# A change to a kernel

A Trainium2 kernel in raw Bass. Each change is traced through the code before it is run; then its result is given, and at the end why.

## The inputs

From the reference program:

~~~python
D_MODEL = 2048
BATCH = 1
SEQ = 256
DEPTH = 2
HEAD_DIM = 128
MIX_WIDTH = 2048
Q_BLOCK = 128
ROPE_THETA = 10000.0
EPS = 1e-6
MASKED = -1e30
FORCED = 1e9
NSA_HEADS = 8
NSA_KV_GROUPS = 2
NSA_CMP_LEN = 32
NSA_CMP_STRIDE = 16
NSA_CMP_HIDDEN = 256
NSA_SEL_LEN = 64
NSA_SEL_TOPN = 16
NSA_WINDOW = 512
DIFF_HEADS = 4
DIFF_QK_DIM = 64
DIFF_V_DIM = 128
DSA_HEADS = 12
DSA_KV_HEADS = 4
IDX_HEADS = 16
IDX_DIM = 64
DSA_TOPK_MAX = 256
MEM_HEADS = 4
MEM_LEN = 256
EVEN_SPLITS = (
    NSA_HEADS * HEAD_DIM,
    6 * NSA_KV_GROUPS * HEAD_DIM,
    NSA_HEADS * 3,
    NSA_HEADS * HEAD_DIM,
    DIFF_HEADS * 2 * DIFF_QK_DIM,
    DIFF_HEADS * 2 * DIFF_QK_DIM,
    DIFF_HEADS * DIFF_V_DIM,
    DIFF_HEADS * DIFF_V_DIM,
    MEM_HEADS * HEAD_DIM,
    MEM_HEADS * HEAD_DIM,
)
EVEN_IN = sum(EVEN_SPLITS)
ODD_IN = sum(ODD_SPLITS)
N_MIXERS = 2
N_ATTN_LAYERS = (DEPTH + N_MIXERS - 1) // N_MIXERS
N_RNN_LAYERS = DEPTH // N_MIXERS
GRID_W = 64
N_KV_HEADS = 4
CONV_W = 4
def setup_inputs(seed=0):
    out = dict(first_inputs(seed))
    for name, value in second_inputs(seed + 1).items():
        if name != "x":
            out[name + "_2"] = value
    return out
def setup_inputs(seed=0):
    import zlib
    import numpy as np
    out = dict(_drawn_inputs(seed))
    spreads = {}
    factors = {'mem_norm_gain': 8.0,
     'mem_qk_gain': 8.0,
     'nsa_qk_gain': 8.0,
     'diff_qk_gain': 4.472,
     'diff_lambda': 5.586,
     'diff_subln_gain': 4.977,
     'dsa_qk_gain': 8.0,
     'norm_mix_2': 3.554,
     'norm_ffn_2': 2.804,
     'attn_q_gain_2': 8.0,
     'attn_k_gain_2': 8.0,
     'rnn_b_a_2': 49.386,
     'rnn_b_i_2': 36.29,
     'rnn_conv_b_2': 3.407}
    for name, (base, spread) in spreads.items():
        noise = np.random.default_rng([zlib.crc32(name.encode()), seed]).standard_normal(out[name].shape)
        drawn = base * np.exp(spread * noise) if base else spread * noise
        out[name] = __import__('jax').numpy.asarray(drawn.astype(out[name].dtype))
    for name, factor in factors.items():
        out[name] = (out[name] * factor).astype(out[name].dtype)
    return out
~~~

## The kernel

This version passes the check below. Parts that the changes do not touch are left out, as marked.

~~~python
import math
from contextlib import ExitStack
import numpy as np
import concourse.bass as bass
import concourse.mybir as mybir
F32 = mybir.dt.float32
F32R = mybir.dt.float32r
BF16 = mybir.dt.bfloat16
ACT = mybir.ActivationFunctionType
ALU = mybir.AluOpType
AX = mybir.AxisListType.X
P = 128
T = 256
MT = T // P
D = 2048
# ... lines 16 to 21 left out
DIFF_H, DIFF_D = 4, 64
# ... lines 23 to 31 left out
CHUNK = 512
RAW = 4
# ... lines 34 to 38 left out
EVEN = dict(q=0, kc=1024, vc=1280, ks=1536, vs=1792, kw=2048, vw=2304, g=2560, z=2584,
            bq=3608, bk=4120, bv=4632, bz=5144, mq=5656, mz=6168)
EVEN_IN = 6680
ODD = dict(q=0, k=1536, v=2048, iq=2560, ik=3584, iw=3648, z=3664, mq=5200, mz=5712)
# ... lines 43 to 55 left out
GROW = dict(mem=0, nsa=512, diff=1024, subln=1152, dsa=1280, aq=1536, ak=1664, lam=1792)
GROWS = 2048
GC_NORM, GC_MEM, GC_MIX, GC_FFN, GC_N = 0, 32, 48, 80, 112
RC_CONVW, RC_CONVB, RC_BA, RC_BI, RC_LAM, RC_N = 0, 64, 80, 112, 144, 176
CT = {}
# ... lines 61 to 93 left out
class Signal:
    def __init__(self, ctx, nc, name, step=1):
        self.sem = ctx.enter_context(nc.semaphore(name))
        self.base = 0
        self.step = step
    def at(self, n):
        return (self.base + n) * self.step
    def advance(self, n):
        self.base += n
    def mark(self):
        return Mark(self.sem, self.base, self.step)
class Mark:
    def __init__(self, sem, base, step):
        self.sem, self.base, self.step = sem, base, step
    def at(self, n):
        return (self.base + n) * self.step
class Chain:
    def __init__(self, ctx, nc, name):
        self.sem = ctx.enter_context(nc.semaphore(name))
        self.count = 0
# ... lines 114 to 119 left out
def build(nc, i, out):
    ctx = ExitStack()
    with ctx:
# ... lines 123 to 137 left out
        e.RAW = [take(f"weights{s}", [P, GRAN])[0] for s in range(RAW)]
        e.WH, w_off = [None] * HL, None
# ... lines 140 to 142 left out
        e.WL = [take(f"weights_lo{s}", [P, HALF], F32R)[0] for s in range(HL)]
        e.PR, p_off = take("proj", [P, MT, EVEN_IN])
# ... lines 145 to 183 left out
        e.PS = ctx.enter_context(nc.psum_tensor("psum", [P, 8, 512], F32))
# ... lines 185 to 264 left out
        e.s_rooted = Signal(ctx, nc, "s_rooted")
        e.s_scanned = Signal(ctx, nc, "s_scanned")
        e.s_summed = Signal(ctx, nc, "s_summed")
        e.s_gated = Signal(ctx, nc, "s_gated")
        e.s_gw = [Signal(ctx, nc, f"s_gate_weights{s}", 16) for s in range(2)]
# ... lines 270 to 275 stand in the diff
        e.s_gturned = Signal(ctx, nc, "s_gturned")
        e.s_gcopied = Signal(ctx, nc, "s_gcopied")
        e.s_mem = [Signal(ctx, nc, f"s_mem{q}", 16) for q in range(4)]
        e.s_x = [Signal(ctx, nc, f"s_x{q}", 16) for q in range(4)]
        e.s_rows = Signal(ctx, nc, "s_rows", 16)
        e.s_out = Signal(ctx, nc, "s_out", 16)
        e.v_chain, e.a_chain, e.p_chain = (Chain(ctx, nc, f"s_{n}_chain") for n in ("vector", "scalar", "pool"))
        e.gran = 0
        e.parity = 0
# ... lines 285 to 291 stand in the diff
                                                              (EVEN["mq"], EVEN["mz"], 512)], MIXED_LEAD))
        odd = Odd(e)
        flow.add(Gemm, evac="proj", prep=Norm(e, e.X[:], GC_NORM + KT, lead=CHUNK_LEAD), post=odd.heads, beside=odd)
        flow.add(Gemm, evac="resid", prep=LateGated(e, odd, [(ODD["q"], ODD["z"], 1536), (ODD["mq"], ODD["mz"], 512)]))
        gqa = Gqa(e)
        flow.add(Gemm, evac="proj", prep=Norm(e, e.X[:], GC_MIX, lead=CHUNK_LEAD), post=gqa.heads, beside=gqa)
        proj = flow.stages[-1]
        flow.add(Gemm, evac="resid", prep=GqaTurn(e, gqa, proj), beside=GqaLate(gqa, proj.granules), order=LATE_QUARTER)
        flow.add(FfnUp, prep=Norm(e, e.X[:], GC_FFN, lead=CHUNK_LEAD))
        flow.add(FfnDown)
        rnn = Recurrent(e)
        flow.add(Gemm, evac="xy", prep=Norm(e, e.X[:], GC_MIX + KT, lead=HALF_LEAD), beside=rnn)
        flow.add(Gemm, evac="resid", prep=RnnTurn(e, rnn))
        flow.add(FfnUp, prep=Norm(e, e.X[:], GC_FFN + KT, lead=CHUNK_LEAD))
        flow.add(FfnDown)
        flow.add(Store)
        flow.emit()
def plan(e):
# ... lines 310 to 322 left out
    kv = i["mem_w_kv"].rearrange("l (q k p) n -> l p q k n", p=P, k=4)
# ... lines 324 to 334 left out
def load(e, sp, g, dst, src, k=None):
# ... lines 336 to 339 left out
    sp.dma_start(dst, src).then_inc(e.s_load[slot].sem, 16)
# ... lines 341 to 357 left out
class Flow:
    def __init__(self, e):
        self.e, self.stages = e, []
    def add(self, kind, **args):
        prev = self.stages[-1] if self.stages else None
        stage = kind(self.e, prev, **args)
        if prev is not None:
            prev.next = stage
        self.stages.append(stage)
# ... lines 367 to 390 left out
class Stage:
    def __init__(self, e, prev, granules, prep=None):
        self.e, self.prev, self.next, self.prep = e, prev, None, prep
        self.g0, self.granules = e.gran, granules
        self.hi, self.lo, self.used = e.s_hi.mark(), e.s_lo.mark(), e.s_used.mark()
        self.load = [s.mark() for s in e.s_load]
        if prep is not None:
            prep.follow(prev)
        end_granules(e, granules)
    def fetched(self, j):
        return self.prev is None and isinstance(j, int) and j < 4
    def opening(self, j):
        return self.g0 == 0 and isinstance(j, int) and j == 0
    def split_hi(self, act, j, slot, rounds, n=GRAN):
        e = self.e
        if not self.opening(j):
            act.wait_ge(self.load[slot].sem, self.load[slot].at(rounds))
# ... lines 408 to 415 stand in the diff
            e.nc.scalar.activation(e.WH[(2 * slot + b) % HL][:, 0:n // 2], e.RAW[slot][:, b * n // 2:(b + 1) * n // 2],
                                   ACT.Copy).then_inc(self.hi.sem, 1)
    def split_lo(self, dve, j, slot, n=GRAN):
        e = self.e
        for b in range(2):
# ... lines 421 to 426 stand in the diff
    banked = True
    def before_load(self, sp, j):
        pass
    def pool(self, pool):
# ... lines 431 to 435 left out
class Gemm(Stage):
    def __init__(self, e, prev, evac, prep=None, post=None, beside=None, order=()):
        gm = e.queue.pop(0)
        self.beside = beside
        self.view = gm["view"]
        self.chunks = gm["chunks"]
        self.widths = [w for x, w in self.chunks]
        n = len(self.widths)
        super().__init__(e, prev, 4 * n, prep)
        self.kind, self.post, self.last = evac, post, n - 1
        self.order = list(order) + [(c, q) for c in range(n) for q in range(4) if (c, q) not in order]
        self.done = {c: j for j, (c, q) in enumerate(self.order)}
        self.behind = prev is not None and prev.banked
        self.first_bank = e.parity if self.behind else 0
        e.parity = (self.first_bank + n) % 2
        self.evac = e.s_evac.mark()
        e.s_evac.advance(n)
        if prep is not None:
            prep.end()
        if post is not None:
            post.end()
        if beside is not None:
            beside.end()
    def banks(self, c):
        at = 2 * ((self.first_bank + c) % 2)
        return slice(at, at + 2)
    def freed(self, c):
        return self.evac.sem, self.evac.at(self.last + c)
    def ready(self):
        return [(self.evac.sem, self.evac.at(q + 1)) for q in range(4)]
    def sync(self, sp):
        e = self.e
        for j, (c, q) in enumerate(self.order):
            w = self.widths[c]
            if self.prev is not None:
                self.prev.before_load(sp, j)
            if self.beside is not None:
# ... lines 473 to 479 stand in the diff
    def evacuate(self, eng, c):
        e, (x0, w) = self.e, self.chunks[c]
        eng.wait_ge(self.used.sem, self.used.at(2 * self.done[c] + 2))
        src = e.PS[:, self.banks(c), 0:w]
        if self.kind in ("proj", "xy", "kv"):
            if self.kind == "kv":
                dst = e.KV[:, c // 2][:, :, c % 2 * CHUNK:c % 2 * CHUNK + w]
            elif self.kind == "xy":
                dst = self.beside.tokens(c)
            else:
                dst = e.PR[:, :, x0:x0 + w]
# ... lines 491 to 494 left out
            else:
                runs = [(0, w, ACT.Gelu_apprx_tanh if self.kind == "xy" and c >= KT // 4 else ACT.Copy)]
            for lo, hi, func in runs:
                for m in range(MT):
                    ins = e.nc.scalar.activation(dst[:, m, lo:hi], src[:, m, lo:hi], func, scale=e.RS[:, m:m + 1])
# ... lines 500 to 511 left out
        prep, post = self.prep, self.post
# ... lines 513 to 531 left out
    def vector(self, dve):
        mine = self.kind == "resid"
        prep, post = self.prep, self.post
        for j, (c, q) in enumerate(self.order):
# ... lines 536 to 545 left out
            if self.beside is not None:
                self.beside.vector(dve, j)
# ... lines 548 to 551 left out
    def pool(self, pool):
        for part in (self.prep, self.beside, self.post):
            if part is not None:
                part.pool(pool)
    def tensor(self, pe):
        e, prep = self.e, self.prep
        if prep is not None:
            prep.before_tensor(pe)
        for j, (c, q) in enumerate(self.order):
            w, banks = self.widths[c], self.banks(c)
            if q == 0 and c >= 2:
                pe.wait_ge(self.evac.sem, self.evac.at(c - 1))
            elif q == 0 and self.behind:
                pe.wait_ge(*self.prev.freed(c))
# ... lines 566 to 575 stand in the diff
                            last = e.nc.tensor.matmul(e.PS[:, banks.start + m, 0:w], a, x, start=(kk == 0 and n == 0),
                                                      stop=(kk == KT - 1 and n == 2))
                last.then_inc(self.used.sem, 1)
                if b == 0 and j < 4 and prep is not None:
                    prep.mid_tensor(pe, j)
            if j < 4 and prep is not None:
                prep.after_tensor(pe, j)
            if self.beside is not None:
                self.beside.tensor(pe, j)
            if c == self.last and self.next is not None:
                self.next.prep.early_tensor(pe, q)
class First(Stage):
    banked = False
    def __init__(self, e, prev):
        super().__init__(e, prev, 0)
    def sync(self, sp):
        pass
    def before_load(self, sp, j):
# ... lines 594 to 600 stand in the diff
            sp.dma_start(e.CT[:, P:CT_N], i["consts"][:, P:CT_N]).then_inc(e.s_const.sem, 16)
        if j in (6, 8, 10, 12):
# ... lines 603 to 608 stand in the diff
        act.wait_ge(e.s_gturned.sem, e.s_gturned.at(1))
        e.nc.scalar.activation(e.GC[:, GC_MEM:GC_MEM + 16], e.PS[:, 3, 0:16], ACT.Copy).then_inc(e.s_gcopied.sem, 1)
        act.wait_ge(e.s_gcopied.sem, e.s_gcopied.at(1))
    def vector(self, dve):
# ... lines 613 to 618 left out
class Constants:
# ... lines 620 to 622 left out
    def __init__(self, e):
        i = e.i
        self.e = e
        flat = lambda a: a.rearrange("(a n) -> a n", a=1) if len(a.shape) == 1 else a.rearrange("(a j) n -> a (j n)", a=1)
        self.row_loads = [(GROW["mem"], flat(i["mem_qk_gain"].rearrange("l j n -> (l j) n"))), (GROW["nsa"], flat(i["nsa_qk_gain"][0])),
                          (GROW["diff"], flat(i["diff_qk_gain"][0])), (GROW["dsa"], flat(i["dsa_qk_gain"][0])),
                          (GROW["subln"], flat(i["diff_subln_gain"][0])), (GROW["aq"], flat(i["attn_q_gain_2"][0])),
                          (GROW["ak"], flat(i["attn_k_gain_2"][0])), (GROW["lam"], flat(i["diff_lambda"][0]))]
        self.used = e.s_used.mark()
        self.col_loads = [(16, 0, "norm_gain", 32), (GC_MIX, 0, "norm_mix_2", 32), (GC_FFN, 0, "norm_ffn_2", 32), (RC_CONVW, 1, "rnn_conv_w_2", 64), (RC_CONVB, 1, "rnn_conv_b_2", 16), (RC_BA, 1, "rnn_b_a_2", 32),
                          (0, 2, "rnn_b_i_2", 32), (32, 2, "rnn_lambda_2", 32)]
    def sync(self, sp, s):
        pass
    def pool(self, pool):
        e, i = self.e, self.e.i
        pool.wait_ge(self.used.sem, self.used.at(4))
        for at, t, name, n in self.col_loads:
            src = i[name]
            src = src.rearrange("a (k p) -> (a k) p", p=P) if len(src.shape) == 2 else src.rearrange("a l (k p) -> (a l k) p", p=P)
            if t == 0:
                pool.wait_ge(e.s_gturned.sem, e.s_gturned.at(1))
            pool.dma_start(e.ROWS[at:at + n, t, :], src).then_inc(e.s_cols.sem, 16)
        pool.dma_start(e.ROWS[64:128, 2, :], i["nsa_cmp_pos"][0].rearrange("j l d -> (j l) d")).then_inc(e.s_cols.sem, 16)
        pool.dma_start(e.W2[:], i["nsa_cmp_w2"][0].rearrange("j (i p) d -> p j i d", p=P)).then_inc(e.s_cols.sem, 16)
        for at, src in self.row_loads:
            pool.dma_start(e.G[:, at:at + src.shape[1]], src.to_broadcast([P, src.shape[1]])).then_inc(e.s_rows.sem, 16)
# ... lines 649 to 656 left out
    def scalar(self, act, s):
        e, nc = self.e, self.e.nc
        if s == self.COPY:
# ... lines 660 to 664 left out
            nc.scalar.activation(e.PET[:], e.PS[:, 5, 64:128], ACT.Copy).then_inc(e.s_gcopied.sem, 1)
# ... lines 666 to 690 left out
class Store(Stage):
    def __init__(self, e, prev):
        super().__init__(e, prev, 0)
        self.out, self.evac = e.s_out.mark(), prev.evac
        e.s_out.advance(4)
    def sync(self, sp):
        e = self.e
        dst = e.out[0].rearrange("(m p) d -> p m d", p=P)
        for part, (m, lo, hi) in enumerate(((slice(0, MT), 0, 2), (slice(0, 1), 2, 4), (slice(1, 2), 2, 3), (slice(1, 2), 3, 4))):
            cols = slice(lo * CHUNK, hi * CHUNK)
            sp.wait_ge(self.evac.sem, self.evac.at(part + 1))
            sp.dma_start(dst[:, m, cols], e.X[:, m, cols]).then_inc(self.out.sem, 16)
# ... lines 703 to 709 left out
class Lead:
    def __init__(self, banks, early_tensor, early_halves, late_tensor, late_halves, mid_tensor={}, before=()):
        self.banks, self.mid_tensor, self.before = banks, mid_tensor, before
        self.early_tensor, self.early_halves = early_tensor, early_halves
        self.late_tensor, self.late_halves = late_tensor, late_halves
CHUNK_LEAD = Lead((4, 5, 6, 7, 4, 5, 6, 7), {0: 0, 1: 1, 2: 2}, {2: 0, 3: 1}, {1: 3}, {0: 2, 3: 3})
STREAM = Lead((4, 5, 6, 7, 4, 5, 6, 7), {}, {}, {0: 2, 1: 3}, {2: 2, 3: 3}, {0: 1}, (0, 1))
MIXED_LEAD = Lead((4, 5, 6, 7, 4, 5, 6, 7), {1: 0, 2: 1, 3: 2}, {3: 0}, {1: 3}, {0: 1, 1: 2, 3: 3})
HALF_LEAD = Lead((6, 7, 6, 7, 4, 5, 6, 7), {}, {}, {0: 2, 1: 3}, {0: 0, 1: 1, 2: 2, 3: 3})
class Turn:
    gain = None
    def __init__(self, e, tile, lead=None):
        self.e, self.tile, self.lead = e, tile, lead
        self.banks = tuple(range(8)) if lead is None else lead.banks
        self.turned, self.ahi, self.alo = e.s_turned.mark(), e.s_ahi.mark(), e.s_alo.mark()
        self.final = None
# ... lines 726 to 728 left out
    def ready(self, pe, k):
# ... lines 730 to 747 left out
        elif 0 in self.lead.before:
            self.turn(pe, 0)
    def mid_tensor(self, pe, q):
        if self.lead is not None and q in self.lead.mid_tensor:
            self.turn(pe, self.lead.mid_tensor[q])
    def after_tensor(self, pe, q):
        if self.lead is not None and q in self.lead.late_tensor:
            self.turn(pe, self.lead.late_tensor[q])
    def early_tensor(self, pe, q):
# ... lines 757 to 762 left out
        if self.lead is not None and q in self.lead.late_halves:
# ... lines 764 to 771 left out
        if self.lead is not None and q in self.lead.late_halves:
# ... lines 773 to 778 left out
    def turn_hi(self, act, q, parts=(0, 1)):
        e = self.e
        for b in (2 * q + part for part in parts):
            act.wait_ge(self.turned.sem, self.turned.at(b + 1))
            src = e.PS[:, self.banks[b], :]
            if self.gain is None:
                ins = e.nc.scalar.activation(e.AH[:, 2 * b:2 * b + 2, :].rearrange("p k t -> p (k t)"), src, ACT.Copy)
            else:
                for k in (2 * b, 2 * b + 1):
                    ins = e.nc.scalar.activation(e.AH[:, k, :], src[:, (k % 2) * T:(k % 2 + 1) * T], ACT.Copy,
                                                 scale=e.GC[:, self.gain + k:self.gain + k + 1])
            ins.then_inc(self.ahi.sem, 1)
    def turn_lo(self, dve, q, parts=(0, 1)):
        e = self.e
        for b in (2 * q + part for part in parts):
            dve.wait_ge(self.ahi.sem, self.ahi.at(b + 1))
            src = e.PS[:, self.banks[b], :]
            if self.gain is None:
                ins = e.nc.vector.tensor_tensor(e.AL[:, 2 * b:2 * b + 2, :].rearrange("p k t -> p (k t)"), src,
                                                e.AH[:, 2 * b:2 * b + 2, :].bitcast(F32).rearrange("p k t -> p (k t)"), ALU.subtract)
            else:
                for k in (2 * b, 2 * b + 1):
                    ins = e.nc.vector.scalar_tensor_tensor(e.AL[:, k, :], src[:, (k % 2) * T:(k % 2 + 1) * T],
                                                           e.GC[:, self.gain + k:self.gain + k + 1], e.AH[:, k, :].bitcast(F32),
                                                           ALU.mult, ALU.subtract)
            ins.then_inc(self.alo.sem, 1)
    def end(self):
# ... lines 806 to 825 stand in the diff
            m = q - 2
            if m:
                act.wait_ge(self.square.sem, self.square.at(m))
            e.nc.scalar.activation(e.JUNK[:, 0, :], self.src[:, m, :], ACT.Square, accum_out=self.ss[:, m:m + 1]).then_inc(self.square.sem, 1)
        if q == 3:
            act.wait_ge(self.mean.sem, self.mean.at(1))
            e.nc.scalar.activation(self.rt, self.ms, ACT.Sqrt).then_inc(self.root.sem, 1)
    def after_lo(self, dve, q):
        super().after_lo(dve, q)
        e = self.e
        if q == 3:
            dve.wait_ge(self.square.sem, self.square.at(MT))
            e.nc.vector.tensor_scalar(self.ms, self.ss, 1.0 / D, EPS, ALU.mult, ALU.add).then_inc(self.mean.sem, 1)
            dve.wait_ge(self.root.sem, self.root.at(1))
            e.nc.vector.reciprocal(e.RS[:], self.rt).then_inc(self.scaled.sem, 1)
    def end(self):
        super().end()
        for s, n in ((self.e.s_square, MT), (self.e.s_mean, 1), (self.e.s_root, 1), (self.e.s_scaled, 1)):
            s.advance(n)
class LateGated(Turn):
    def __init__(self, e, mixer, parts, lead=CHUNK_LEAD):
        tiles = [val + t * P for val, gate, w in parts for t in range(w // P)]
        super().__init__(e, lambda k, m: e.PR[:, m, tiles[k]:tiles[k] + P], lead)
        self.mixer, self.gated = mixer, e.s_gated.mark()
        self.pieces = [(val + t, gate + t) for val, gate, w in parts for t in range(0, w, CHUNK)]
        e.s_gated.advance(4)
    def follow(self, prev):
        self.evac, self.chunks = prev.evac, prev.chunks
    def ready(self, pe, k):
# ... lines 855 to 858 left out
    def pool(self, pool):
        e = self.e
        for q, (val, gate) in enumerate(self.pieces):
# ... lines 862 to 865 left out
            e.nc.gpsimd.tensor_tensor(y, y, e.PR[:, :, gate:gate + CHUNK], ALU.mult).then_inc(self.gated.sem, 1)
def heads(view, at, n, w=DH):
    return view[:, :, at:at + n * w].rearrange("p m (h d) -> p m h d", h=n)
class Heads:
    def __init__(self, e, groups, extra, extra_at, funcs, chunks, gains="pool"):
        self.e, self.funcs, self.gains, self.tables = e, funcs, gains, e.s_tables.mark()
        self.roped = e.s_roped.mark()
        self.evac, self.square, self.hsquare, self.hmean, self.hroot, self.hnorm = (
            s.mark() for s in (e.s_evac, e.s_square, e.s_hsquare, e.s_hmean, e.s_hroot, e.s_hnorm))
        self.chunks = [[] for _ in chunks]
        of = lambda x: [c for c, (x0, w) in enumerate(chunks) if x0 <= x < x0 + w][0]
        for col, count, w, gain, rot in groups:
            view = heads(e.PR, col, count, w)
            ends = [max(of(col + h * w), of(col + (h + 1) * w - 1)) for h in range(count)]
            for c in sorted(set(ends)):
                a, b = ends.index(c), ends.index(c) + ends.count(c)
                assert ends[a:b] == [c] * (b - a)
                self.chunks[c].append(dict(v=view[:, :, a:b, :], gain=gain, rot=rot, chunk=c, cols=range(col + a * w, col + b * w)))
        if extra is not None:
            free = of(extra_at)
            assert not any(job["gain"] is not None for job in self.chunks[free])
            self.chunks[free].append(dict(v=extra[0], gain=extra[1], rot=None, chunk=free, cols=()))
        self.norms = 0
        for jobs in self.chunks:
            at = 0
            for job in jobs:
                if job["gain"] is not None:
                    size = MT * job["v"].shape[2] * job["v"].shape[3]
                    job["sq"] = e.HSQ[:, at:at + size]
                    at += size
                    job["index"] = self.norms
                    self.norms += 1
        self.jobs = [job for jobs in self.chunks for job in jobs]
# ... lines 899 to 901 left out
    def runs(self, c0, w):
        out, at = [], c0
        for lo, hi, func in sorted(self.funcs, key=lambda r: r[0]):
            lo, hi = max(lo, c0), min(hi, c0 + w)
# ... lines 906 to 917 left out
        at = 64 + (job["index"] % 5 * 3 + kind) * 16
# ... lines 919 to 955 left out
    def gain(self, job):
# ... lines 957 to 1034 left out
class Pairs:
    TURN, VALUES, STATS = 1, 2, 304
    def __init__(self, e, turns, pairs, E, PT):
        self.e, self.turns, self.pairs, self.E, self.PT = e, turns, pairs, E, PT
        self.at = {p["slot"]: n for n, p in enumerate(pairs)}
        self.order = sorted(turns)
        self.hturned, self.hcopied, self.score, self.negmax, self.exp, self.clamped, self.inverse, self.factor, self.pturned, self.pcopied, \
            self.pv, self.first, self.stored = (s.mark() for s in (e.s_hturned, e.s_hcopied, e.s_score, e.s_negmax, e.s_exp, e.s_clamped, e.s_inverse,
                                                                   e.s_factor, e.s_pturned, e.s_pcopied, e.s_pv, e.s_first, e.s_stored))
        self.factors = [n for n, p in enumerate(pairs) if p["factor"] is not None]
        self.sums = [n for n, p in enumerate(pairs) if p["sum"] == "pair"]
# ... lines 1046 to 1058 left out
        at = self.STATS + (n % 4 * 5 + kind) * 2
# ... lines 1060 to 1068 left out
    def ready(self, n):
        return self.exp.sem, self.exp.at(2 * n + 2)
    def copy(self, act, n):
        if n:
            act.wait_ge(self.pv.sem, self.pv.at(n))
        self.e.nc.scalar.activation(self.PT[:, :, 0:self.pairs[n]["keys"]], self.TP(n), ACT.Copy).then_inc(self.pcopied.sem, 1)
# ... lines 1075 to 1081 left out
    def tensor(self, pe, s):
        e, nc = self.e, self.e.nc
        if s in self.turns:
            t, k = self.turns[s], self.order.index(s)
            for ready in t["ready"]:
                pe.wait_ge(*ready)
# ... lines 1088 to 1092 left out
                    last = nc.tensor.transpose(e.PS[:, 7, j * P:(j + 1) * P], t["view"][:, m, h * P:(h + 1) * P], e.CT[:, 0:P])
            last.then_inc(self.hturned.sem, 1)
        if s in self.at:
            n = self.at[s]
            p = self.pairs[n]
            for ready in p["scores"]:
                pe.wait_ge(*ready)
# ... lines 1100 to 1107 left out
        if self.VALUES and s - self.VALUES in self.at:
# ... lines 1109 to 1113 left out
            for ready in p["values"]:
                pe.wait_ge(*ready)
# ... lines 1116 to 1120 left out
        if s - self.TURN in self.at:
            n = self.at[s - self.TURN]
            pe.wait_ge(*self.ready(n))
# ... lines 1124 to 1150 left out
    def vector(self, dve, s):
# ... lines 1152 to 1166 left out
        if s - 2 - self.VALUES in self.at:
# ... lines 1168 to 1179 left out
                    ins = nc.vector.scalar_tensor_tensor(p["dst"][:, i, :], self.O(n)[:, i, :], r[:, i:i + 1], p["dst"][:, i, :], ALU.mult, ALU.add)
            elif p["sum"] == "pair":
                nc.vector.tensor_scalar(p["dst"], self.O(n)[:, 0, :], r[:, 0:1], None, ALU.mult).then_inc(self.first.sem, 1)
                dve.wait_ge(self.first.sem, self.first.at(self.sums.index(n) + 1))
                ins = nc.vector.scalar_tensor_tensor(p["dst"], self.O(n)[:, 1, :], r[:, 1:2], p["dst"], ALU.mult, ALU.add)
            else:
                ins = nc.vector.tensor_tensor(p["dst"], self.O(n), r.unsqueeze(2).to_broadcast([P, 2, DH]), ALU.mult)
            ins.then_inc(self.stored.sem, 1)
class Even(Pairs):
# ... lines 1189 to 1193 left out
    def __init__(self, e):
        c, pr, kv = EVEN, e.PR, e.KV[:, 0]
        self.e, self.heads = e, even_heads(e)
        evac = e.s_evac.mark()
        self.evac = evac
# ... lines 1199 to 1201 left out
        ready = self.heads.final
# ... lines 1203 to 1209 left out
        turns = {8: turn(kv, 0, [ready(None)], ()), 9: turn(kv, 256, [ready(None)], (None,)),
# ... lines 1211 to 1214 left out
                 44: turn(pr, c["mq"], [ready(c["mq"]), (self.added.sem, self.added.at(2))]), 45: turn(pr, c["mq"] + 256, [ready(c["mq"])])}
        self.order, self.turns, self.hcopied = sorted(turns), turns, e.s_hcopied.mark()
        pairs = []
        for h in range(NSA_H):
            g = h // NSA_R * DH
            for m in range(MT):
                pairs.append(dict(slot=self.ATTEND + 2 * h + m, keys=(m + 1) * P, q=[head(h * DH, m)] * 2,
                                  k=[keys(pr, c[x] + g)[:, 0:m + 1, :] for x in ("ks", "kw")], v=[keys(pr, c[x] + g) for x in ("vs", "vw")],
                                  mask=(e.CB[:], m * P), scores=[self.turned(h * DH), self.turned(c["kw"]), (self.compressed.sem, self.compressed.at(2))],
                                  values=[(evac.sem, evac.at(6)), (self.ccopied.sem, self.ccopied.at(2))], dst=head(h * DH, m), sum="pair",
                                  factor=pr[:, m, c["g"] + 3 * h + 1:c["g"] + 3 * h + 3]))
        for h in range(0, DIFF_H, 2):
            q, k, v = ([c[x] + (h + i) * DH for i in range(2)] for x in ("bq", "bk", "bv"))
            for m in range(MT):
                for part in range(2):
                    rows = slice(part * DIFF_D, (part + 1) * DIFF_D)
                    pairs.append(dict(slot=self.DIFF + 2 * h + 2 * m + part, keys=(m + 1) * P, q=[pr[rows, m, x:x + DH] for x in q],
                                      k=[pr[rows, 0:m + 1, x:x + DH] for x in k], v=[keys(pr, x) for x in v], mask=(e.CB[:], m * P),
                                      scores=[self.turned(q[0]), self.turned(k[0])], values=[(evac.sem, evac.at(9))],
                                      dst=pr[:, m, q[0]:q[0] + 2 * DH].rearrange("p (i d) -> p i d", i=2), sum="before" if part else None,
# ... lines 1235 to 1277 left out
    def tensor(self, pe, s):
# ... lines 1279 to 1306 left out
        if s in self.SECOND:
# ... lines 1308 to 1312 left out
            last.then_inc(self.second.sem, 1)
# ... lines 1314 to 1347 left out
    def scalar(self, act, s):
# ... lines 1349 to 1352 left out
        if s - 1 in self.FOLD:
            j = self.FOLD.index(s - 1)
            act.wait_ge(self.group.sem, self.group.at((j + 1) * self.GROUPS))
            nc.scalar.activation(self.PARTS[:, j, :], e.PS[:, 6 - j, 0:CMP_HID], ACT.Copy).then_inc(self.parts.sem, 1)
# ... lines 1357 to 1362 left out
        if s == self.SECOND[0] + 2:
            act.wait_ge(self.second.sem, self.second.at(1))
# ... lines 1365 to 1372 left out
        if s == self.PROBS + 2:
            act.wait_ge(self.cturned.sem, self.cturned.at(1))
            for m in range(MT):
                nc.scalar.activation(self.ECT(m), e.PS[0:64, 6 + m, :], ACT.Copy).then_inc(self.ccopied.sem, 1)
# ... lines 1377 to 1385 left out
        at = self.STATS_AT + (2 * k + m) * 8
        return self.e.STAT[:, at:at + 8]
    def vector(self, dve, s):
# ... lines 1389 to 1414 left out
        if s == self.SECOND[0] + 3:
# ... lines 1416 to 1419 left out
            gain = e.G[0:64, GROW["nsa"] + DH:GROW["nsa"] + 2 * DH]
# ... lines 1421 to 1430 left out
        if s == self.SECOND[1] + 2:
            dve.wait_ge(self.second.sem, self.second.at(2))
# ... lines 1433 to 1436 left out
        if s == self.CHOSEN + 2:
# ... lines 1438 to 1441 left out
            for m in range(MT):
                nc.vector.tensor_tensor(self.used(m), self.used(m), wide(0, m), ALU.subtract).then_inc(self.csub.sem, 1)
# ... lines 1444 to 1474 left out
        if s == self.SUBLAYER + 1:
# ... lines 1476 to 1478 left out
            gain = e.G[:, GROW["subln"]:GROW["subln"] + DH].unsqueeze(1).unsqueeze(1).to_broadcast([P, MT, DIFF_H, DH])
            nc.vector.tensor_tensor(v, v, gain, ALU.mult).then_inc(self.normed.sem, 1)
class Odd(Pairs):
    UNITS = {9: (0, 3), 10: (1, 3), 12: (0, 0), 13: (1, 0), 17: (0, 1), 18: (1, 1), 19: (0, 2), 20: (1, 2)}
    TWICE, SELECT, ATTEND, MEMORY = 9, 23, 31, 43
    def __init__(self, e):
        c, pr, kv = ODD, e.PR, e.KV[:, 1]
        self.e, self.heads = e, odd_heads(e)
        evac = e.s_evac.mark()
# ... lines 1488 to 1491 left out
        ready = self.heads.final
# ... lines 1493 to 1495 left out
        turns = {7: turn(pr, c["iq"] + 768, [ready(c["iq"] + 768)]), 8: turn(pr, c["mz"], [(self.copied.sem, self.copied.at(1))], n=1),
# ... lines 1497 to 1506 left out
        for h in range(0, DSA_H, 2):
            for m in range(MT):
                n = (m + 1) * P
                pairs.append(dict(slot=self.ATTEND + h + m, keys=n, q=[head(x * DH, m) for x in (h, h + 1)],
# ... lines 1511 to 1513 left out
                                  dst=pr[:, m, h * DH:(h + 2) * DH].rearrange("p (i d) -> p i d", i=2), sum=None, factor=None))
# ... lines 1515 to 1525 left out
        self.evac = evac
# ... lines 1527 to 1552 left out
    def scalar(self, act, s):
        super().scalar(act, s)
        e, nc = self.e, self.e.nc
        if s - 2 in self.UNITS:
# ... lines 1557 to 1561 left out
            src = e.PS[:, 4:6, :].rearrange("p b (a k) -> p b a k", a=2)
# ... lines 1563 to 1593 left out
    def select(self, dve, rnd):
# ... lines 1595 to 1603 left out
        if rnd < self.rounds:
            src = acc if rnd == 0 else work
# ... lines 1606 to 1613 left out
class Gqa(Pairs):
# ... lines 1615 to 1617 left out
    def __init__(self, e):
        pr = e.PR
        self.e, self.heads = e, gqa_heads(e)
        k0, v0 = GQA_H * DH, (GQA_H + GQA_G) * DH
        ready = self.heads.final
        turn = lambda x, head: dict(view=pr[:, :, x:x + 2 * P], heads=2, ready=[ready(head)], cols=range(x, x + 2 * P))
        turns = {8: turn(k0, k0), 9: turn(k0 + 256, k0)}
        for g in range(GQA_G):
            for half in range(2):
                turns[11 + 4 * g + half] = turn(g * 512 + half * 256, g * 512)
        self.order, self.turns, self.hcopied = sorted(turns), turns, e.s_hcopied.mark()
        keys = lambda x: pr[:, :, x:x + DH]
        pairs = []
        for h in range(GQA_H):
            k = k0 + h // (GQA_H // GQA_G) * DH
            pairs.append(dict(slot=self.SCORES + h, keys=T, q=[pr[:, m, h * DH:(h + 1) * DH] for m in range(MT)], k=[keys(k)] * 2, mask=None,
                              scores=[self.turned(h * DH), self.turned(k0), self.turned(k0 + 256)], sum=None, factor=None))
        kept = (GQA_H + 2 * GQA_G) * DH
        self.kept = [pr[:, n // 7, kept + n % 7 * 512:kept + (n % 7 + 1) * 512] for n in range(12)]
        super().__init__(e, turns, pairs, pr[:, 1, kept + 5 * 512:kept + 6 * 512].rearrange("p (i k) -> p i k", i=2), None)
        self.evac, self.normed, self.tables = e.s_evac.mark(), e.s_normed.mark(), e.s_tables.mark()
        self.V = lambda h, kt: pr[:, kt, v0 + h // (GQA_H // GQA_G) * DH:v0 + (h // (GQA_H // GQA_G) + 1) * DH]
        self.out = None
# ... lines 1641 to 1645 left out
        at = kt * T + i * P
        return self.e.PS[:, 5, at:at + P]
    def ready(self, n):
        return self.normed.sem, self.normed.at(n + 1)
    def copy(self, act, n):
        if n >= 12:
            act.wait_ge(self.out.turned.sem, self.out.turned.at((n - 12) // 2 + 1))
        self.e.nc.scalar.activation(self.kept[n % 12], self.e.PS[:, 5, :], ACT.Copy).then_inc(self.pcopied.sem, 1)
# ... lines 1654 to 1660 left out
    def scalar(self, act, s):
        super().scalar(act, s)
        if s == 2:
            for j, name in enumerate(("axcos", "axsin")):
                src = self.e.CT[:, CT[name]:CT[name] + 128].rearrange("p (m n) -> p m n", m=MT)
# ... lines 1666 to 1680 left out
class GqaTurn(Turn):
    def __init__(self, e, gqa, proj):
        self.gqa = gqa
        super().__init__(e, None, Lead((), {}, {}, {}, {}))
        gqa.out = self
        a = proj.banks(proj.last)
        self.banks = (6, a.start, a.start + 1, 6, a.start, a.start + 1, 6, 7)
# ... lines 1688 to 1706 left out
    def hi(self, act, b):
        act.wait_ge(self.turned.sem, self.turned.at(b + 1))
        self.e.nc.scalar.activation(self.e.AH[:, 2 * b:2 * b + 2, :].rearrange("p k t -> p (k t)"), self.e.PS[:, self.banks[b], :], ACT.Copy).then_inc(self.ahi.sem, 1)
    def lo(self, dve, b):
        dve.wait_ge(self.ahi.sem, self.ahi.at(b + 1))
        self.e.nc.vector.tensor_tensor(self.e.AL[:, 2 * b:2 * b + 2, :].rearrange("p k t -> p (k t)"), self.e.PS[:, self.banks[b], :],
                                       self.e.AH[:, 2 * b:2 * b + 2, :].bitcast(F32).rearrange("p k t -> p (k t)"), ALU.subtract).then_inc(self.alo.sem, 1)
# ... lines 1714 to 1729 left out
class GqaLate:
    def __init__(self, gqa, at):
        self.gqa, self.shift = gqa, at
# ... lines 1733 to 1753 left out
class FfnUp(Stage):
    def __init__(self, e, prev, prep):
        gm = e.queue.pop(0)
        self.n = D_FF // CHUNK
        self.flip = e.parity
        self.views = gm["gate"]["view"], gm["up"]["view"]
        super().__init__(e, prev, 8 * self.n, prep)
        self.gate, self.hid, self.hturned, self.hcopied = (s.mark() for s in (e.s_gate, e.s_hid, e.s_hturned, e.s_hcopied))
        for s in (e.s_gate, e.s_hid, e.s_hturned, e.s_hcopied):
            s.advance(self.n)
        prep.end()
# ... lines 1765 to 1776 left out
    def copy_hidden(self, act, f):
        e = self.e
        act.wait_ge(self.hturned.sem, self.hturned.at(f + 1))
        e.nc.scalar.activation(e.HT[:, bass.ds(f * 4, 4), :].rearrange("p k t -> p (k t)"),
                               e.PS[:, 4:6, :].rearrange("p b n -> p (b n)"), ACT.Copy).then_inc(self.hcopied.sem, 1)
# ... lines 1782 to 1850 left out
    def tensor(self, pe):
        e, prep = self.e, self.prep
        def products(f, part, turn_at=None):
            first = isinstance(f, int) and f == 0
            for q in range(4):
                if first and part == 0:
                    pe.wait_ge(prep.alo.sem, prep.alo.at(2 * q + 2))
                if q == 0 and first:
                    pe.wait_ge(self.prev.evac.sem, self.prev.evac.at(3 + part))
# ... lines 1860 to 1862 left out
                for b in range(2):
                    pe.wait_ge(self.lo.sem, self.lo.at(f * 16 + part * 8 + q * 2 + b + 1))
                    for k in range(2):
                        kk = q * 4 + b * 2 + k
                        for m in range(MT):
                            hi, lo = (a[:, kk, m * P:(m + 1) * P] for a in (e.AH, e.AL))
# ... lines 1869 to 1884 left out
class FfnDown(Stage):
    def __init__(self, e, prev):
        self.src = e.queue.pop(0)["down"]
        self.n = FT // 4
        super().__init__(e, prev, FT)
        self.evac = e.s_evac.mark()
        self.part = e.s_part.mark()
        e.s_evac.advance(4)
        e.s_part.advance(2)
        self.BANK = (prev.bank(0), prev.bank(1)), (6, 4)
    def ready(self):
# ... lines 1896 to 1899 left out
        at = KT - 4 if isinstance(j, int) and j == self.n - 1 else 0
# ... lines 1901 to 1943 left out
    def vector(self, dve):
        final = self.n - 1
        def body(j):
            for q in range(4):
                dve.wait_ge(self.hi.sem, self.hi.at(j * 8 + q * 2 + 1))
# ... lines 1949 to 1963 left out
    def add(self, dve, m, chunk, n):
        x = self.e.X[:, m, chunk * CHUNK:(chunk + n) * CHUNK]
        b = self.BANK[m][chunk // 2] + chunk % 2
        return self.e.nc.vector.tensor_tensor(x, x, self.e.PS[:, b:b + n, :].rearrange("p b n -> p (b n)"), ALU.add)
    def carry_vector(self, dve):
        dve.wait_ge(self.part.sem, self.part.at(1))
        self.add(dve, 0, 2, 2).then_inc(self.evac.sem, 1)
        dve.wait_ge(self.part.sem, self.part.at(2))
# ... lines 1972 to 1974 left out
    def products(self, kk, h, m, hh, hl, q, s, at, first=False, final=False, part=None):
        e = self.e
        hi, lo = (a[:, q, m * P:(m + 1) * P] for a in (hh, hl))
        for b in range(2):
            if b and part is not None:
                last.then_inc(part.sem, 1)
# ... lines 1981 to 1984 left out
    def tensor(self, pe):
        up = self.prev
        final = self.n - 1
        def body(j):
            hh, hl = self.tiles(j)
            for q in range(4):
                first = isinstance(j, int) and j == 0 and q == 0
                for h in range(2):
                    pe.wait_ge(self.lo.sem, self.lo.at(j * 8 + q * 2 + h + 1))
# ... lines 1994 to 2011 left out
        at = lambda h, k: (2 * (2 + h) + k) % HL
        for k in range(2):
            pe.wait_ge(self.lo.sem, self.lo.at(final * 8 + 4 + k + 1))
# ... lines 2015 to 2017 left out
        for k in range(2):
            pe.wait_ge(self.lo.sem, self.lo.at(final * 8 + 6 + k + 1))
            last = self.products(None, 1, 0, hh, hl, 2 + k, at(1, k), 0, final=(k == 1))
        last.then_inc(self.part.sem, 1)
# ... lines 2022 to 2028 left out
class Recurrent:
# ... lines 2030 to 2032 left out
    def __init__(self, e):
        self.e = e
        self.turned, self.centre, self.conv, self.score, self.sigmoid, self.input, self.decay, self.radicand, self.rooted, \
            self.scanned, self.summed, self.rates, self.evac, self.square = (
                s.mark() for s in (e.s_stage_a, e.s_centre, e.s_conv, e.s_score, e.s_sigmoid, e.s_input, e.s_decay, e.s_radicand,
                                   e.s_rooted, e.s_scanned, e.s_summed, e.s_rates, e.s_evac, e.s_square))
        self.gw = [s.mark() for s in e.s_gw]
# ... lines 2040 to 2132 left out
    def vector(self, dve, s):
# ... lines 2134 to 2141 left out
        if k is not None:
            for b in range(2):
                n = 2 * k + b
                dve.wait_ge(self.centre.sem, self.centre.at(n + 1))
                for tap, shift in ((0, 2), (1, 1), (3, -1)):
                    for j in range(2):
                        at = 2 * n + j
                        dst = e.XC[:, at, max(shift, 0):T + min(shift, 0)]
                        src = e.PS[:, 4 + b, j * T + max(-shift, 0):j * T + T - max(shift, 0)]
# ... lines 2151 to 2203 left out
class RnnTurn(Turn):
# ... lines 2205 to 2207 left out
    def __init__(self, e, rnn):
        self.rnn = rnn
        super().__init__(e, lambda k, m: rnn.tokens(KT // 4 + k // 4)[:, m, k % 4 * P:(k % 4 + 1) * P], CHUNK_LEAD)
        self.gated = e.s_gated.mark()
        e.s_gated.advance(4)
    def follow(self, prev):
        self.evac = prev.evac
    def ready(self, pe, k):
# ... lines 2216 to 2236 left out
    def turn_hi(self, act, q):
        e = self.e
        act.wait_ge(self.gated.sem, self.gated.at(q + 1))
        e.nc.scalar.activation(e.AH[:, 4 * q:4 * q + 4, :], e.XC[:, 4 * q:4 * q + 4, :], ACT.Copy).then_inc(self.ahi.sem, 1)
# ... lines 2241 to 2251 left out
    def early_tensor(self, pe, q):
# ... lines 2253 to 2294 left out
~~~

## The check

Each version is built for the chip and then run in the instruction-level simulator with its race detector on. The run must end, and the outputs must be finite and agree with the reference within bounds. A version can fail by a data race, a semaphore race, a deadlock, NaN or inf, wrong values, a read of memory that it has not written, or a refusal by the build. The simulator fills memory that was never written with NaN and refuses most reads of bytes that still belong to an earlier tile.

## Change 1, to the kernel above

~~~diff
--- before.py
+++ after.py
@@ -270,6 +270,9 @@
         e.s_const = Signal(ctx, nc, "s_const", 16)
         e.s_ident = Signal(ctx, nc, "s_ident", 16)
         e.s_opening = Signal(ctx, nc, "s_opening", 16)
+        e.s_early = Signal(ctx, nc, "s_early", 16)
+        e.s_openhi = Signal(ctx, nc, "s_openhi")
+        e.s_openlo = Signal(ctx, nc, "s_openlo")
         e.s_part = Signal(ctx, nc, "s_part")
         e.s_cols = Signal(ctx, nc, "s_cols", 16)
         e.s_gains = Signal(ctx, nc, "s_gains", 16)
@@ -285,7 +288,7 @@
         e.queue = plan(e)
         flow = Flow(e)
         flow.add(First)
-        flow.add(Gemm, evac="kv", prep=Norm(e, e.PR[:, :, 0:D], GC_MEM, loaded=e.s_mem, lead=STREAM), beside=Constants(e))
+        flow.add(Gemm, evac="kv", prep=Norm(e, e.PR[:, :, 0:D], GC_MEM, loaded=e.s_mem, lead=STREAM, early=e.s_early), beside=Constants(e))
         even = Even(e)
         flow.add(Gemm, evac="proj", prep=Norm(e, e.X[:], GC_NORM, loaded=e.s_x, lead=CHUNK_LEAD), post=even.heads, beside=even)
         flow.add(Gemm, evac="resid", prep=LateGated(e, even, [(EVEN["q"], EVEN["z"], 1024), (EVEN["bq"], EVEN["bz"], 512),
@@ -408,8 +411,13 @@
         for b in range(2):
             if self.opening(j):
                 self.prep.turn_hi(act, 0, (b,))
-                part = (e.s_opening, self.load[0])[b]
-                act.wait_ge(part.sem, part.at(1))
+                if b == 0:
+                    act.wait_ge(e.s_opening.sem, e.s_opening.at(1))
+                    e.nc.scalar.activation(e.WH[0][:, 0:n // 4], e.RAW[0][:, 0:n // 4], ACT.Copy).then_inc(e.s_openhi.sem, 1)
+                    act.wait_ge(e.s_opening.sem, e.s_opening.at(2))
+                    e.nc.scalar.activation(e.WH[0][:, n // 4:n // 2], e.RAW[0][:, n // 4:n // 2], ACT.Copy).then_inc(self.hi.sem, 1)
+                    continue
+                act.wait_ge(self.load[0].sem, self.load[0].at(1))
             free = self.used.at(j * 2 + b - HL + 1)
             if not isinstance(j, int) or free > 0:
                 act.wait_ge(self.used.sem, free)
@@ -421,6 +429,12 @@
             s = (2 * slot + b) % HL
             if self.opening(j):
                 self.prep.turn_lo(dve, 0, (b,))
+            if self.opening(j) and b == 0:
+                for k, ready, done in ((0, (e.s_openhi.sem, e.s_openhi.at(1)), e.s_openlo), (1, (self.hi.sem, self.hi.at(1)), self.lo)):
+                    part = slice(k * n // 4, (k + 1) * n // 4)
+                    dve.wait_ge(*ready)
+                    e.nc.vector.tensor_tensor(e.WL[0][:, part], e.RAW[0][:, part], e.WH[0][:, part].bitcast(F32), ALU.subtract).then_inc(done.sem, 1)
+                continue
             dve.wait_ge(self.hi.sem, self.hi.at(j * 2 + b + 1))
             e.nc.vector.tensor_tensor(e.WL[s][:, 0:n // 2], e.RAW[slot][:, b * n // 2:(b + 1) * n // 2],
                                       e.WH[s][:, 0:n // 2].bitcast(F32), ALU.subtract).then_inc(self.lo.sem, 1)
@@ -473,7 +487,9 @@
                 self.beside.sync(sp, j)
             if self.opening(j):
                 dst = e.RAW[0][:].rearrange("p (k n) -> p k n", n=w)
-                sp.dma_start(dst[:, 0:2], self.view(c, q)[:, 0:2]).then_inc(e.s_opening.sem, 16)
+                for k in range(2):
+                    sp.dma_start(dst[:, k:k + 1], self.view(c, q)[:, k:k + 1]).then_inc(e.s_opening.sem, 16)
+                self.prev.second(sp)
                 sp.dma_start(dst[:, 2:4], self.view(c, q)[:, 2:4]).then_inc(e.s_load[0].sem, 16)
             elif not self.fetched(j):
                 load(e, sp, self.g0 + j, e.RAW[j % 4][:, 0:4 * w].rearrange("p (k n) -> p k n", n=w), self.view(c, q), j % 4)
@@ -566,10 +582,15 @@
             for b in range(2):
                 if prep is not None and c == 0:
                     pe.wait_ge(prep.alo.sem, prep.alo.at(2 * q + b + 1))
-                pe.wait_ge(self.lo.sem, self.lo.at(2 * j + b + 1))
+                opening = self.opening(j) and b == 0
+                if not opening:
+                    pe.wait_ge(self.lo.sem, self.lo.at(2 * j + b + 1))
                 wh, wl = (x[(2 * j + b) % HL][:, 0:2 * w].rearrange("p (k n) -> p k n", n=w) for x in (e.WH, e.WL))
                 for k in range(2):
                     kk = q * 4 + b * 2 + k
+                    if opening:
+                        part = (e.s_openlo, self.lo)[k]
+                        pe.wait_ge(part.sem, part.at(1))
                     for m in range(MT):
                         hi, lo = (a[:, kk, m * P:(m + 1) * P] for a in (e.AH, e.AL))
                         for n, (a, x) in enumerate(passes(hi, lo, wh[:, k, :], wl[:, k, :])):
@@ -594,7 +615,8 @@
         e, i = self.e, self.e.i
         if j == 0:
             sp.dma_start(e.CT[:, 0:P], i["consts"][:, 0:P]).then_inc(e.s_ident.sem, 16)
-        if j < 4:
+            sp.dma_start(e.PR[:, :, 0:2 * P], i["mem"][0].rearrange("(m p) d -> p m d", p=P)[:, :, 0:2 * P]).then_inc(e.s_early.sem, 16)
+        if 0 < j < 4:
             sp.dma_start(e.PR[:, :, j * CHUNK:(j + 1) * CHUNK],
                          i["mem"][0].rearrange("(m p) d -> p m d", p=P)[:, :, j * CHUNK:(j + 1) * CHUNK]).then_inc(e.s_mem[j].sem, 16)
         if j == 5:
@@ -603,6 +625,9 @@
             q = (j - 6) // 2
             sp.dma_start(e.X[:, :, q * CHUNK:(q + 1) * CHUNK],
                          i["x"][0].rearrange("(m p) d -> p m d", p=P)[:, :, q * CHUNK:(q + 1) * CHUNK]).then_inc(e.s_x[q].sem, 16)
+    def second(self, sp):
+        e = self.e
+        sp.dma_start(e.PR[:, :, 2 * P:CHUNK], e.i["mem"][0].rearrange("(m p) d -> p m d", p=P)[:, :, 2 * P:CHUNK]).then_inc(e.s_mem[0].sem, 16)
     def scalar(self, act):
         e, i = self.e, self.e.i
         act.dma_start(e.ROWS[0:16, 0, :], i["mem_norm_gain"].rearrange("(k p) -> k p", p=P)).then_inc(e.s_gains.sem, 16)
@@ -806,20 +831,25 @@
         for s in (self.e.s_turned, self.e.s_ahi, self.e.s_alo):
             s.advance(KT // 2)
 class Norm(Turn):
-    def __init__(self, e, src, gain, loaded=None, lead=None):
+    def __init__(self, e, src, gain, loaded=None, lead=None, early=None):
         super().__init__(e, lambda k, m: src[:, m, k * P:(k + 1) * P], lead)
         if loaded is not None:
             self.final = [(part.sem, part.at(1)) for part in loaded]
+        self.early = early
         self.src, self.gain = src, gain
         self.square, self.mean, self.root, self.scaled = (s.mark() for s in (e.s_square, e.s_mean, e.s_root, e.s_scaled))
         self.ss, self.ms, self.rt = (e.STAT[:, 2 * j:2 * j + 2] for j in range(3))
     def ready(self, pe, k):
-        if k % 4 == 0:
+        if self.early is not None and k == 0:
+            pe.wait_ge(self.early.sem, self.early.at(1))
+        elif k % 4 == (0 if self.early is None or k > 3 else 2):
             pe.wait_ge(*self.final[k // 4])
     def after_hi(self, act, q):
         super().after_hi(act, q)
         e = self.e
         if q == 2:
+            if self.early is not None:
+                act.wait_ge(self.early.sem, self.early.at(1))
             for part in self.final:
                 act.wait_ge(*part)
         if q >= 2:
~~~

### Trace

1. The hunks in order:
- Three signals are added: `s_early` (step 16), `s_openhi` and `s_openlo` (step 1).
- The memory `Norm` gains `early=e.s_early`.
- `split_hi`, opening granule, b=0: one activation becomes two 512-column ones. They wait `s_opening` at 1 and 2, and increment `s_openhi` and `hi`.
- `split_lo`, the same piece: two subtractions, incrementing `s_openlo` and `lo`.
- `Gemm.sync`: the load of `dst[:, 0:2]` becomes two DMAs on `s_opening`, then `self.prev.second(sp)`, then the old second half on `s_load[0]`.
- `Gemm.tensor`: for the opening b=0, k=0 waits `s_openlo` and k=1 waits `lo`.
- `First.before_load`: columns 0:256 of `mem` go on `s_early`. New `First.second` loads 256:512 on `s_mem[0]`.
- `Norm.ready` and `Norm.after_hi` take the early signal into account.

2. Does every byte of the opening `RAW[0]` still get written? With w=512 and four k rows, the DMAs write row 0, row 1, then rows 2:4. `n // 4` is 512 for GRAN=2048, so the first activation reads row 0 and the second reads row 1. b=1 still reads columns 1024:2048 after `load[0].at(1)`, that is 16. The coverage is complete.

3. Do the counts of `hi` and `lo` stay right? b=0 increments `s_openhi` once and `hi` once; b=1 increments `hi` once more. `hi` reaches 2 after granule 0, matching `self.hi.at(j * 2 + b + 1)` = 2 for b=1. `lo` likewise gets one increment in the new loop and one for b=1. The skipped `free` wait for j=0, b=0 had a value of 1-HL, which is not positive while HL is at least 1, so nothing is lost. These counts agree.

4. Is each matmul behind its operands? For k=0 the PE waits `s_openlo` at 1. That increment follows the DVE read of `WH[0][:, 0:512]`, which waited `s_openhi` at 1, so both WH and WL row 0 are complete. For k=1 it waits `lo` at 1, incremented by the second subtraction after `hi` at 1. For b=1, `opening` is false and `lo.at(2)` is waited. `AH` and `AL` are covered by `prep.alo.at(b+1)`. The PE path closes.

5. Could a later writer overtake the first half's readers, since their increments are on new semaphores? The PE waits `s_openlo` before k=0, and `used` is incremented only after k=1. A rewrite of `WH[0]` behind `used` therefore follows both DVE reads. The slot reload conditions in `load` are left out, but the DVE issues the row-0 subtraction before the ones that increment `lo`, and the Trainium skill states that VectorE's queue is strict FIFO. That statement concerns the queue; completion of the row-0 read is also established for anything behind `used`. No printed line shows a gap.

6. Is the split memory load covered? `PR` columns 0:256 hold k=0 and k=1, and 256:512 hold k=2 and k=3. In `ready`, k=0 waits `early` at 1. k=1 falls to the `elif`, where 1 % 4 is compared with 2 and does not match. k=2 matches and waits `final[0]`. k=3 waits nothing more. k=4 is above 3, so the comparison is with 0 and it waits `final[1]`; k=8 and k=12 wait the next two. For the `X` norms `early` is None, which gives the old rule. `after_hi` at q=2 waits `early` and all four parts before the square reads the full row. The caller of `ready` is partly left out, but the printed rule fits calls per k and calls per bank pair.

7. Does SP order block anything? SP issues ident, early, row 0, row 1, `second`, then rows 2:4, with no wait between them in the printed lines. `self.prev` of the first Gemm is `First`, which defines `second`. `First` takes zero granules, so the Gemm has `g0 == 0`; the next Gemm starts at a higher granule and `opening` is false there. `if 0 < j < 4` keeps parts 1 to 3. No cycle appears.

8. What does a wait for `s_opening` at 1 prove? The lines are `for k in range(2): sp.dma_start(dst[:, k:k + 1], ...).then_inc(e.s_opening.sem, 16)`. Between the two calls SP waits for nothing, so both DMAs are in flight together. Each contributes 16, and the semaphore ends at 32. ACT waits for `at(1)` = 16 and then reads row 0.

9. Are the two DMAs ordered by the queue they share? The Trainium skill's DMA page says that completion is not FIFO per issuing engine, and that the 16 engines finish independently, each posting +1. It also gives this very case: when two DMAs in flight share one semaphore, a wait for the first multiple can pass before the first has landed, because the second's early completions fill the count. By hand: engines 0 to 11 finish row 0 (12), engine 12 to 15 lag, and engines 0 to 3 finish row 1 (4). The sum is 16, the wait passes, and the lagging partitions of row 0 are still unwritten.

10. Does another line close that? The only waits in front of the row-0 activation are `turn_hi`, behind transposes that depend on `early` and `s_mem[0]`, and `s_opening` at 1. Likely nothing closes the gap. The wait at 2 (32) is sound, being the full total.

11. How do the neighbouring signals compare? Loads whose parts are consumed separately have their own signals: `s_mem` and `s_x` are lists of four, and `s_ident` is apart from `s_const`. Before the change `s_opening` carried one DMA of 16. It is now the printed case of an intermediate wait with the next increment already in flight.

12. Weighing: the bank, count, shape and memory-coverage suspicions close on printed lines. The remaining fault is that `e.s_opening.at(1)` can be met by increments from either of two unordered DMAs. It is a structural property of the waits, present on every schedule, and a detector looking at semaphores meets it at the wait itself. The stale read of `RAW[0]` row 0 is its consequence and comes second. The forecast is a semaphore race on `s_opening`.

Verdict before the run: it fails with a semaphore race (chance of passing: 7 in 100).

### Result

The version failed with a semaphore race.

~~~text
SemaphoreRace: Activation (I-1044) waits for semaphore $193 s_opening >= 16, which can be met by SP (I-118) (incremented it to 16) and also by SP (I-119) (incremented it to 32): on hardware the wait may pass after either.
~~~

## Trying a fix

Steps 8 and 9 found this fault: I-118 and I-119 are SP's row-0 and row-1 loads, and I-1044 is Activation's `at(1)` wait for 16 on $193 `s_opening`. Row 1 needs its own semaphore, leaving each at a full 16; the other added signals carry one increment each.

~~~diff
--- before.py
+++ after.py
@@ -271,4 +271,5 @@
         e.s_ident = Signal(ctx, nc, "s_ident", 16)
         e.s_opening = Signal(ctx, nc, "s_opening", 16)
+        e.s_openrow = Signal(ctx, nc, "s_openrow", 16)
         e.s_early = Signal(ctx, nc, "s_early", 16)
         e.s_openhi = Signal(ctx, nc, "s_openhi")
@@ -415,5 +416,5 @@
                     act.wait_ge(e.s_opening.sem, e.s_opening.at(1))
                     e.nc.scalar.activation(e.WH[0][:, 0:n // 4], e.RAW[0][:, 0:n // 4], ACT.Copy).then_inc(e.s_openhi.sem, 1)
-                    act.wait_ge(e.s_opening.sem, e.s_opening.at(2))
+                    act.wait_ge(e.s_openrow.sem, e.s_openrow.at(1))
                     e.nc.scalar.activation(e.WH[0][:, n // 4:n // 2], e.RAW[0][:, n // 4:n // 2], ACT.Copy).then_inc(self.hi.sem, 1)
                     continue
@@ -488,6 +489,6 @@
             if self.opening(j):
                 dst = e.RAW[0][:].rearrange("p (k n) -> p k n", n=w)
-                for k in range(2):
-                    sp.dma_start(dst[:, k:k + 1], self.view(c, q)[:, k:k + 1]).then_inc(e.s_opening.sem, 16)
+                for k, part in enumerate((e.s_opening, e.s_openrow)):
+                    sp.dma_start(dst[:, k:k + 1], self.view(c, q)[:, k:k + 1]).then_inc(part.sem, 16)
                 self.prev.second(sp)
                 sp.dma_start(dst[:, 2:4], self.view(c, q)[:, 2:4]).then_inc(e.s_load[0].sem, 16)
~~~

Each row load now ends at 16 on its own semaphore, so neither Activation wait can be met by the other DMA. The patch takes one more hardware semaphore; the message's number 193 suggests room below 256. The reload of `RAW[0]` rests on left-out waits, and the row-0 subtraction completes on `s_openlo` ahead of `lo` on the same engine, a pattern that the kernel already relies on elsewhere. A hidden second fault is possible but less likely than a pass. Chance of passing: 87 in 100.

The patched version passed the check.

The run confirms that separate semaphores for rows 0 and 1 remove the reported race and that no second fault shows in the check; the patched version was not run on a chip. The patch cures the fault. Row 0 can still be copied before row 1 lands, so no part of the change is given up; the patch costs one more semaphore.

## Why change 1 failed

The deciding rule comes from the Trainium skill's DMA page: up to 16 engines each post +1 independently, so while two DMAs are in flight on one semaphore, only the full total shows that either has landed. Before change 1, `s_opening` carried a single DMA, so its full count was that DMA's completion.

A chip would be harmed by the failing version: ACT could read partitions of row 0 not yet landed, and DVE could do the same after `s_openhi`. The page reports such stale partitions on trn2; this kernel on a chip was not run.

The trace in hindsight. The forecast was right, and steps 8 and 9 decided it.

Step 10 is false in "The only waits in front of the row-0 activation are `turn_hi`": ACT first passes the waits on `s_gturned.at(1)` and `s_gcopied.at(1)` in `First.scalar`. Neither concerns the opening DMAs, so the conclusion stands. Its `s_mem[0]` dependence is also doubtful: `turn_hi` for b=0 waits `turned.at(1)`, likely for k=0 and 1, where `ready` waits only `early`; the turning lines are left out.

Step 5 rested on the left-out lines of `load`, and step 6 on a partly left-out caller. The patched version keeps both arrangements and passes in the simulator.

To carry over. When one DMA is split in two for earlier consumption, check whether both parts increment one semaphore while a consumer waits for the first part's count and the second part's increments are ordered neither after that wait nor after the first part's increments. A shared queue does not make that intermediate count identify the first DMA.
